# A change to a kernel

A Trainium2 kernel in raw Bass. Each change is traced through the code before it is run; then its result is given, and at the end why.

## The inputs

From the reference program:

~~~python
D_MODEL = 1024
BATCH = 1
SEQ = 512
DEPTH = 2
CHUNK = 64
Q_BLOCK = 128
N_MIXERS = 3
EPS = 1e-6
RET_HEADS = 4
RET_DK = D_MODEL
RET_DV = 2 * D_MODEL
RET_HK = RET_DK // RET_HEADS
RET_HV = RET_DV // RET_HEADS
RET_IN = 2 * RET_DK + 2 * RET_DV
ROPE_BASE = 10000.0
FOX_HEADS = 16
FOX_HD = 64
FOX_W = FOX_HEADS * FOX_HD
FOX_IN = 4 * FOX_W + FOX_HEADS
FOX_FORGET_BIAS = 2.0
GLA_HEADS = 4
GLA_DK = D_MODEL // 2
GLA_DV = D_MODEL
GLA_HK = GLA_DK // GLA_HEADS
GLA_HV = GLA_DV // GLA_HEADS
GLA_RANK = 16
GLA_TAU = 16.0
GLA_IN = 2 * GLA_DK + 2 * GLA_DV + GLA_RANK
MAX_POS_OFFSET = 100000
DEPTH_2 = 1
SB_HEADS = 8
SB_HEAD_DIM = 128
SB_WIDTH = SB_HEADS * SB_HEAD_DIM
SB_BLOCK = 128
GDN_HEADS = 8
GDN_HEAD_DIM = 128
GDN_WIDTH = GDN_HEADS * GDN_HEAD_DIM
GDN_CONV = 4
GDN_CHUNK = 64
PEER_HEADS = 8
PEER_N_KEYS = 128
PEER_N_EXPERTS = PEER_N_KEYS * PEER_N_KEYS
PEER_D_KEY = 256
PEER_HALF = PEER_D_KEY // 2
PEER_TOPK = 16
PEER_TOKEN_BLOCK = 128
def setup_inputs(seed=0):
    out = dict(first_inputs(seed))
    for name, value in second_inputs(seed + 1).items():
        if name != "x":
            out[name + "_2"] = value
    return out
def setup_inputs(seed=0):
    import zlib
    import numpy as np
    out = dict(_drawn_inputs(seed))
    spreads = {}
    factors = {'norm_g': 3.372,
     'fox_b_f': 2.947,
     'fox_q_gain': 8.0,
     'fox_k_gain': 8.0,
     'final_g': 3.359,
     'mix_norm_w_2': 3.047,
     'sb_q_norm_w_2': 26.807,
     'sb_k_norm_w_2': 26.07,
     'gdn_out_norm_w_2': 17.558,
     'ffn_norm_w_2': 26.44}
    for name, (base, spread) in spreads.items():
        noise = np.random.default_rng([zlib.crc32(name.encode()), seed]).standard_normal(out[name].shape)
        drawn = base * np.exp(spread * noise) if base else spread * noise
        out[name] = __import__('jax').numpy.asarray(drawn.astype(out[name].dtype))
    for name, factor in factors.items():
        out[name] = (out[name] * factor).astype(out[name].dtype)
    return out
~~~

## The kernel

This version passes the check below. Parts that the changes do not touch are left out, as marked.

~~~python
import math
from contextlib import ExitStack, contextmanager
import numpy as np
import concourse.bass as bass
import concourse.mybir as mybir
F32 = mybir.dt.float32
F32R = mybir.dt.float32r
BF16 = mybir.dt.bfloat16
I32 = mybir.dt.int32
U32 = mybir.dt.uint32
ALU = mybir.AluOpType
ACT = mybir.ActivationFunctionType
AX = mybir.AxisListType.X
P = 128
S = 512
D = 1024
TT = S // P
KT = D // P
CW = 512
KH = KT // 2
EPS = 1e-6
RET_HEADS, RET_HK, RET_HV, RET_DV = 4, 256, 512, 2048
FOX_HEADS, FOX_HD = 16, 64
SB_HEADS, SB_HD = 8, 128
GDN_HEADS, GDN_HD, CONV = 8, 128, 4
PEER_HEADS, PEER_KEYS, TOPK = 8, 128, 16
NEG = -1.0e30
JOIN_PIECES = 128
JOIN_ROWS = PEER_KEYS * PEER_KEYS * 2 // JOIN_PIECES
C_IDENT = 0
# ... lines 31 to 38 left out
C_SEL = 913
# ... lines 40 to 75 left out
        self.engine, self.sem, self.n, self.base = engine, sem, 0, 0
# ... lines 77 to 89 left out
def build(nc, a, out):
# ... lines 91 to 94 left out
    def sem(name):
        of_stages.append(nc.alloc_semaphore(name))
        return of_stages[-1]
# ... lines 98 to 101 left out
    def sbuf(stack, name, shape, dt=F32, side=None):
        return stack.enter_context(nc.sbuf_tensor(name, shape, dt, side=side))
# ... lines 104 to 110 left out
    roots = cst[:, C_SEL + 1:C_SEL + 1 + TT]
    ident = cst[:, C_IDENT:C_IDENT + P]
    ones = cst[:, C_ONES:C_ONES + P]
    pb = ctx.enter_context(nc.psum_tensor("proj_banks", [P, 4, CW], F32))
    pa = ctx.enter_context(nc.psum_tensor("work_banks", [P, 4, CW], F32))
# ... lines 116 to 128 left out
    def join_rows(sp, pieces=1):
        for piece in range(state["joined"], min(state["joined"] + pieces, JOIN_PIECES)):
            rows = slice(piece // 2 * JOIN_ROWS, (piece // 2 + 1) * JOIN_ROWS)
# ... lines 132 to 195 left out
    def project(pe, first, n, feature_major, act, split_k=False, ready=None):
        g0 = state["g"] + first
        a_hi, a_lo = act
        with rounds(pe, n // 2) as i:
            for slot in range(2):
                opens, closes = not (split_k and slot == 1), not (split_k and slot == 0)
                for h in range(2):
                    pe.wait_ge(w_split[h], i * 2 + (g0 + slot + 2))
                    for t in range(4):
                        if h == 0 and opens:
                            pe.wait_ge(tile_free[t], i * 2 + (g0 + slot + 1))
# ... lines 207 to 240 left out
    def at(i, slot, t, n=1):
        return bass.ds(i * 8 + (slot * 4 + t), n)
    def input_parts(st, tag, tiles, side=None):
# ... lines 244 to 257 left out
    def output_norm(tag, w_src, n, src, then, into, work, gain_row, gate=None, modulated=False, first=None,
# ... lines 259 to 264 left out
        e_ready, root_done, first_root_done, diag_ready = (sem(tag + "on_e_ready"), sem(tag + "on_root"),
# ... lines 266 to 272 left out
        with ExitStack() as st:
# ... lines 274 to 279 left out
            with nc.Block() as block:
# ... lines 281 to 293 left out
                def _(pe):
                    def half_product(c, h, of):
                        opens, closes = not (split_k and c % 2), not (split_k and c % 2 == 0)
                        pe.wait_ge(w_split[h], g0 + c + 2)
                        for t in of:
                            if h == 0 and opens:
                                pe.wait_ge(tile_free[t], g0 + c + 1)
                            for k in range(KH):
# ... lines 302 to 304 left out
                                cols = slice(t * P, (t + 1) * P)
# ... lines 306 to 312 left out
                    def turn(t):
                        pe.wait_ge(diag_ready, t + 1)
# ... lines 315 to 395 left out
                def _(dve):
                    link = Steps(dve, step)
                    def store(c, t):
                        half = c // per_half
                        cols = half_of(half)
# ... lines 401 to 409 left out
                    def offset(t):
                        if first is not None:
                            dve.wait_ge(sq_done, t + 1)
                            nc.vector.tensor_scalar(ss[:, 2, t:t + 1], ss[:, 0, t:t + 1], EPS / D, EPS * EPS,
                                                    ALU.mult, ALU.add).then_inc(e_ready, 1)
                    def scales(t):
# ... lines 416 to 418 left out
                        nc.vector.tensor_scalar_mul(dg[:, t, :], ident, root).then_inc(diag_ready, 1)
# ... lines 420 to 422 left out
                    def keep_low(m):
                        dve.wait_ge(ht_read, m + 1)
                        if modulated:
                            for f in range(4):
                                k, cols = 4 * (m % 2) + f, slice(m // 2 * P, (m // 2 + 1) * P)
# ... lines 428 to 438 left out
                    for c in range(n):
# ... lines 440 to 443 left out
                        if c == 0:
                            dve.wait_ge(inp.ready, tiles)
                            dve.wait_ge(g_loaded, 16)
                            if modulated:
                                dve.wait_ge(shift_full, 1)
                                nc.vector.tensor_copy(shift, pa[:, 0, 0:KT]).then_inc(shift_ready, 1)
                                nc.vector.scalar_tensor_tensor(gain[:, :], gate[:, D:2 * D], 1.0, gain[:, :],
                                                               ALU.add, ALU.mult).then_inc(gain_ready, 1)
# ... lines 452 to 476 left out
                def _(pool):
# ... lines 478 to 482 left out
                    for half in range(2):
                        cols = half_of(half)
# ... lines 485 to 492 left out
    def retention(mod, gate_row, then, right):
# ... lines 494 to 501 left out
        with ExitStack() as st:
            cols = sbuf(st, "mod0_cols", [P, 4 * KT])
# ... lines 504 to 509 left out
            with ExitStack() as st2:
# ... lines 511 to 517 left out
                rows = raw[0][0:4 * KT, 0, 0:P]
                shift, scale = affine[:, 0:KT], affine[:, KT:2 * KT]
# ... lines 520 to 527 left out
                def sums(q):
                    if q < 2:
                        return gate_sum[:, q * CW:(q + 1) * CW]
                    return mod[:, (q - 2) * CW:(q - 1) * CW] if q < 6 else gate_sum[:, (q - 6) * CW:(q - 5) * CW]
# ... lines 532 to 553 left out
                with nc.Block() as block:
                    @block.sync
                    def _(sp):
# ... lines 557 to 567 left out
                        sp.dma_start(rows[0:KT, :], a["c"].rearrange("a (k p) -> (a k) p", p=P)).then_inc(rows_loaded, 16)
# ... lines 569 to 612 left out
                    def _(pe):
# ... lines 614 to 632 left out
                        def scale_columns(half, out_tile):
                            pe.wait_ge(sum_ready, half + 1)
                            for b in range(4):
                                lo = half * CW + b * P
# ... lines 637 to 639 left out
                        def spread_sums(qs):
                            for q in qs:
# ... lines 642 to 645 left out
                                nc.tensor.matmul(pa[:, b, :], ones, sums(q), start=True, stop=True).then_inc(mod_full, 1)
                        pe.wait_ge(cst_loaded, 16)
                        pe.wait_ge(rows_loaded, 48)
                        nc.tensor.transpose(pb[:, 3, 0:4 * KT], rows, ident[0:4 * KT, 0:4 * KT]).then_inc(cols_full, 1)
# ... lines 650 to 669 left out
                    def _(dve):
# ... lines 671 to 693 left out
                        def modulate(k):
                            if k >= 2:
                                dve.wait_ge(h_ready, k - 1)
                            nc.vector.tensor_scalar(tmp[:, k % 2, :], xt[:, k, :], scale[:, k:k + 1], shift[:, k:k + 1],
                                                    ALU.mult, ALU.add).then_inc(tmp_ready, 1)
# ... lines 699 to 718 left out
                        def rotate(c):
                            i, slot = c // 2, c % 2
                            for pair in range(2):
                                lo, hi = 2 * pair, 2 * pair + 1
# ... lines 723 to 725 left out
                                nc.vector.tensor_tensor(t1[:, 2, :], pb[:, lo, :], sin, ALU.mult
                                                        ).then_inc(tile_free[lo], 1)
                                nc.vector.tensor_tensor(t1[:, 3, :], pb[:, hi, :], cos, ALU.mult)
                                nc.vector.tensor_tensor(t1[:, 1, :], pb[:, hi, :], sin, ALU.mult
                                                        ).then_inc(tile_free[hi], 1)
                                dve.wait_ge(tile_free[hi], g0 + c + 2)
# ... lines 732 to 734 left out
                        for counted in tile_full + tile_free + w_split + [first_used]:
                            nc.vector.engine_nop().then_inc(counted, 1)
# ... lines 737 to 768 left out
                        nc.vector.engine_nop().then_inc(early_used, 1)
                        affine_columns(1, pa[:, 0, 0:4], pa[:, 1, 0:4])
                        nc.vector.engine_nop().then_inc(early_used, 1)
# ... lines 772 to 792 left out
                    def _(act):
# ... lines 794 to 804 left out
                        nc.scalar.copy(cols[:, KT:4 * KT], pb[:, 3, KT:4 * KT]).then_inc(cols_ready, 1)
# ... lines 806 to 846 left out
            with ExitStack() as st2:
# ... lines 848 to 853 left out
                with nc.Block() as block:
# ... lines 855 to 945 left out
                    def _(pool):
                        for n in range(RET_HEADS * TT):
                            h, t = n // TT, n % TT
                            pool.wait_ge(nrm_ready, n + 1)
                            cols = slice(h * RET_HV, (h + 1) * RET_HV)
# ... lines 951 to 1007 left out
    def forgetting(mod, gate_row, then, parts, right, right2):
# ... lines 1009 to 1012 left out
        with ExitStack() as st:
# ... lines 1014 to 1026 left out
            with ExitStack() as st2:
# ... lines 1028 to 1048 left out
                with nc.Block() as block:
                    @block.sync
                    def _(sp):
                        sp.dma_start(mod[:, 2 * D:3 * D], gate_row[0].partition_broadcast(P)).then_inc(gate_loaded, 16)
                        sp.wait_ge(cleared, 1)
                        for copy in range(2):
                            cols = slice(32 * copy, 32 * copy + H)
# ... lines 1056 to 1059 left out
                        for half in range(2):
                            rows = slice(half * FOX_HD, (half + 1) * FOX_HD)
# ... lines 1062 to 1076 left out
                    def _(pe):
# ... lines 1078 to 1084 left out
                        def logits(m):
                            pe.wait_ge(scaled, 2 * m + 2)
                            for t in range(TT):
                                width = (t + 1) * P
                                for half in range(2):
                                    rows = slice(half * FOX_HD, (half + 1) * FOX_HD)
# ... lines 1091 to 1213 left out
                    def _(act):
# ... lines 1215 to 1222 left out
                        def roots(group):
# ... lines 1224 to 1279 left out
            with ExitStack() as st2:
# ... lines 1281 to 1284 left out
                def scores_of(half, j):
                    bank = banks[3 * half + min(j, 2)]
                    return bank[:, 2 * P:3 * P] if j == 3 else bank[:, 0:S - j * P]
# ... lines 1288 to 1292 left out
                with nc.Block() as block:
# ... lines 1294 to 1299 left out
                    def _(pe):
                        def scores(m):
                            for j in range(TT):
                                for half in range(2):
                                    rows = slice(half * FOX_HD, (half + 1) * FOX_HD)
# ... lines 1305 to 1378 left out
            output_norm("fox_", then_out, 2, sg, then, parts, (z, gain, trash, gy, dg, ss), a["mix_norm_w_2"][0],
                        gate=mod, first=(a["final_g"], first_gain, y))
        return osb, parts
    def stick_breaking(parts, osb, x_away, then):
# ... lines 1383 to 1387 left out
        with ExitStack() as st:
# ... lines 1389 to 1395 left out
            with ExitStack() as st2:
# ... lines 1397 to 1400 left out
                with nc.Block() as block:
# ... lines 1402 to 1455 left out
                    def _(act):
# ... lines 1457 to 1473 left out
                        for c in range(n):
                            split_second(high, c)
                            if c == 0:
                                for t in range(TT):
                                    nc.scalar.activation(x[:, t, :], final_normed[:, t, :], ACT.Copy,
                                                         scale=roots[:, t:t + 1]).then_inc(x_scaled, 1)
# ... lines 1480 to 1486 left out
                            for t in range(TT if c >= 4 else 0):
                                act.wait_ge(tile_full[t], g0 + c + 2)
                                nc.scalar.copy(v[:, t, (c - 4) * CW:(c - 3) * CW], pb[:, t, :]).then_inc(tile_free[t], 1)
# ... lines 1490 to 1496 left out
            with ExitStack() as st2:
# ... lines 1498 to 1511 left out
                def of_tile(tile_, h, j, first=0):
                    lo = first_of[bank_of[j]] + col_of[j]
# ... lines 1514 to 1516 left out
                with nc.Block() as block:
# ... lines 1518 to 1643 left out
                    def _(pool):
# ... lines 1645 to 1651 left out
                        def sums_so_far(h):
                            for n, j in enumerate((2, 1)):
# ... lines 1654 to 1656 left out
                                nc.gpsimd.tensor_tensor(of_tile(soft, h, j, 1), of_tile(soft, h, j, 1),
                                                        of_tile(soft, h, j + 1), ALU.add).then_inc(acc_ready, 1)
# ... lines 1659 to 1664 left out
    def delta_inputs(parts, qkv, sc, sig, osb, o_away, z_away, then):
# ... lines 1666 to 1669 left out
        with ExitStack() as st:
# ... lines 1671 to 1699 left out
            with nc.Block() as block:
# ... lines 1701 to 1771 left out
                def _(dve):
# ... lines 1773 to 1803 left out
                    def convolve(c, tiles):
                        for t in tiles:
# ... lines 1806 to 1808 left out
                            for tap in range(CONV):
# ... lines 1810 to 1816 left out
                                else:
                                    nc.vector.scalar_tensor_tensor(acc[:, t, :], shifted, wcol, acc[:, t, :],
                                                                   ALU.mult, ALU.add).then_inc(acc_ready, 1)
# ... lines 1820 to 1836 left out
                def _(act):
# ... lines 1838 to 1842 left out
                    nc.scalar.activation(sc[:, :, 1, :], ba[:, :, 0:GDN_HEADS].rearrange("p t h -> p h t"), ACT.Exp,
                                         scale=-1.0).then_inc(e_ready, 1)
# ... lines 1845 to 1851 left out
                    def gate_silu(c, tiles):
                        for t in tiles:
# ... lines 1854 to 1857 left out
                            nc.scalar.nop().then_inc(acc_used, 1)
                    def roots(group):
# ... lines 1860 to 1873 left out
                    for t in range(4):
                        nc.scalar.nop().then_inc(acc_used, 1)
                    act.wait_ge(log_scale_set, 1)
                    for c in range(n):
# ... lines 1878 to 1889 left out
                        for t in range(4):
                            act.wait_ge(tile_full[t], g0 + c + 2)
                            if c < QKV:
# ... lines 1893 to 1897 left out
                                nc.scalar.nop().then_inc(tile_free[t], 1)
                            else:
# ... lines 1900 to 1902 left out
                                nc.scalar.nop().then_inc(tile_free[t], 1)
            stage_end(n)
        return z_put
    def delta_rule(qkv, sc, sig, osb, z_put):
        H, LV, HG = GDN_HEADS, 7, 4
        NG = H // HG
# ... lines 1909 to 1917 left out
        with ExitStack() as st:
# ... lines 1919 to 1938 left out
            with nc.Block() as block:
# ... lines 1940 to 1997 left out
                def _(pe):
# ... lines 1999 to 2069 left out
                    def new_values(n):
                        c, h = n // H, n % H
                        if c == 0:
                            pe.wait_ge(inv_ready, nth(NG - 1, LV - 1, HG - 1) if n else nth(NG - 1, LV - 1, 0))
# ... lines 2074 to 2111 left out
                def _(dve):
# ... lines 2113 to 2154 left out
                    def corrected(n):
                        c, h = n // H, n % H
                        dve.wait_ge(ks_full, n - H + 1)
                        nc.vector.scalar_tensor_tensor(u[:, h, :], pa[:, n % 3, 0:P], sc[:, h, 4, c:c + 1], vb(h, c),
                                                       ALU.mult, ALU.add).then_inc(u_ready, 1)
                    def next_state(n):
# ... lines 2161 to 2165 left out
                        elif c + 1 < TT:
                            nc.vector.scalar_tensor_tensor(su[:, h, :], su[:, h, :], sc[:, h, 0, c:c + 1], added,
                                                           ALU.mult, ALU.add).then_inc(state_ready, 1)
# ... lines 2169 to 2333 left out
    def merge(sig, osb, osb_tile, right, ogt, x_from, then):
# ... lines 2335 to 2368 left out
        branch("sb_branch_", osb, w_sb, w_gdn, lambda i, slot, t: nc.vector.tensor_tensor(
            sig[:, 4 * slot + t, :], sig[:, 4 * slot + t, :], pb[:, t, :], ALU.mult))
        osb_tile.close()
        link = Steps(nc.vector, mstep)
        def add(i, slot, t):
            m = 4 * slot + t
            link(nc.vector.tensor_tensor(sig[:, KT + m, :], sig[:, KT + m, :], pb[:, t, :], ALU.mult))
            return nc.vector.tensor_tensor(sig[:, m, :], sig[:, m, :], sig[:, KT + m, :], ALU.add)
        branch("gdn_branch_", ogt, w_gdn, w_out, add)
# ... lines 2378 to 2386 left out
    def peer(st, parts, right, h3, spare, x_away, h_away):
        assert state["joined"] == JOIN_PIECES
        n = 2 * D // CW
        H, NQ, HK, GE = PEER_HEADS, 2 * PEER_HEADS, PEER_HEADS * TOPK, 4
        PRE = 16
        SETS = PRE // GE
        NG = HK // GE
        HALF = HK // 2
        eidx = sbuf(st, "eidx", [P, TT, HK], I32)
        gate = sbuf(st, "egate", [P, TT, HK])
# ... lines 2397 to 2405 left out
        partf = sbuf(st, "peer_partf", [P, HALF])
        i12f = sbuf(st, "peer_if", [P, H, TOPK])
        hot = sbuf(st, "peer_hot", [P, HALF, TOPK])
        ef = sbuf(st, "peer_ef", [P, 2, HALF])
        den = sbuf(st, "peer_den", [P, 2, H // 2])
# ... lines 2411 to 2421 stand in the diff
                out=to, out_offset=None, in_=joined,
                in_offset=bass.IndirectOffsetOnAxis(ap=eidx[:, t, k:k + 1].bitcast(U32), axis=0))
        def top16(values, scratch, out_v, out_i):
            link(nc.vector.max(out_v[:, 0:8], values))
            nc.vector.max_index(out_i[:, 0:8], out_v[:, 0:8], values)
# ... lines 2427 to 2432 left out
        def top_pairs(h):
            link(nc.vector.tensor_tensor(cand[:, :].rearrange("p (i j) -> p i j", i=TOPK),
                                         v12[:, 2 * h, :].unsqueeze(2).broadcast_to([P, TOPK, TOPK]),
                                         v12[:, 2 * h + 1, :].unsqueeze(1).broadcast_to([P, TOPK, TOPK]), ALU.add))
# ... lines 2437 to 2441 left out
        def experts(t, first, heads=4):
            hs, n_of = slice(first, first + heads), heads * TOPK
            last = nc.vector.tensor_tensor(
                gate[:, t, first * TOPK:first * TOPK + n_of].rearrange("p (h k) -> p h k", k=TOPK),
# ... lines 2446 to 2451 left out
            for table, (shift, op) in enumerate(((4, ALU.logical_shift_right), (TOPK - 1, ALU.bitwise_and))):
                link(nc.vector.tensor_scalar(part[:, 0:n_of], flat, shift, None, op))
                link(nc.vector.tensor_copy(partf[:, 0:n_of], part[:, 0:n_of]))
                link(nc.vector.tensor_tensor(
                    hot[:, 0:n_of, :], partf[:, 0:n_of].unsqueeze(2).broadcast_to([P, n_of, TOPK]),
                    cst[:, C_IOTA:C_IOTA + TOPK].unsqueeze(1).broadcast_to([P, n_of, TOPK]), ALU.is_equal))
                hot4 = hot[:, 0:n_of, :].rearrange("p (h k) i -> p h k i", k=TOPK)
                link(nc.vector.tensor_tensor(hot4, hot4, by_head[:, :, table, :].unsqueeze(2)
                                             .broadcast_to([P, heads, TOPK, TOPK]), ALU.mult))
                link(nc.vector.tensor_reduce(ef[:, table, 0:n_of], hot[:, 0:n_of, :], AX, ALU.add))
            link(nc.vector.scalar_tensor_tensor(ef[:, 0, 0:n_of], ef[:, 0, 0:n_of], float(PEER_KEYS), ef[:, 1, 0:n_of],
                                                ALU.mult, ALU.add))
            nc.vector.tensor_copy(eidx[:, t, first * TOPK:first * TOPK + n_of], ef[:, 0, 0:n_of]).then_inc(eidx_ready, 1)
        def softmax(t, half):
            nc.vector.wait_ge(e_ready, 2 * t + half + 1)
            g3 = gate[:, t, half * HALF:(half + 1) * HALF].rearrange("p (h k) -> p h k", k=TOPK)
            link(nc.vector.tensor_reduce(den[:, 0, :], g3, AX, ALU.add))
            link(nc.vector.reciprocal(den[:, 1, :], den[:, 0, :]))
            link(nc.vector.tensor_tensor(g3, g3, den[:, 1, :].unsqueeze(2).broadcast_to([P, 4, TOPK]), ALU.mult))
        def exponentials(t, half):
            nc.scalar.wait_ge(top_ready, 2 * t + half + 1)
            part_of = gate[:, t, half * HALF:(half + 1) * HALF]
            nc.scalar.activation(part_of, part_of, ACT.Exp).then_inc(e_ready, 1)
        gelu_done, coef_ready, diag_ready, v_used, y_added = (
            sem("gelu_done"), sem("coef_ready"), sem("diag_ready"), sem("v_used"),
            sem("y_added"))
        dot_done, h_placed = sem("dot_done"), sem("peer_h_placed")
        x_back = [sem(f"x_back{t}") for t in range(TT)]
        out_stored = [sem(f"out_stored{t}") for t in range(TT)]
        LAST = TT * NG - 1
        SEGMENTS = ((0, 2), (2, 4))
        with ExitStack() as st2:
            kt_ = sbuf(st2, "peer_keys_t", [P, NQ, P])
        right.close()
        split_tiles.close()
        with ExitStack() as st2:
            over_split = sbuf(st2, "rows_over_split", [P, 8, D], side="right")
            over_parts = sbuf(st2, "rows_over_parts", [P, 8, D], side="right")
            qt = spare[:, 0:4, :]
            keys = ur0[:, 0:NQ * P // D, :].rearrange("p j (q n) -> p (j q) n", n=P)
# ... lines 2492 to 2507 stand in the diff
                    return flat((ur0[:, 0:2, :], ur0[:, 2:4, :], spare[:, 4:8, :], h3[:, 0:2, :], h3[:, 2:4, :])[slot])
# ... lines 2509 to 2525 stand in the diff
                @block.sync
                def _(sp):
                    sp.dma_start(keys[:, 0:H, :], a["peer_keys1_2"][0].rearrange("h n d -> n h d")
                                 ).then_inc(k1_loaded, 16)
                    sp.dma_start(keys[:, H:NQ, :], a["peer_keys2_2"][0].rearrange("h n d -> n h d")
# ... lines 2531 to 2538 left out
                    sp.dma_start(xr[:, :], h_away[:, 0, :]).then_inc(h_loaded[0], 16)
                    for t in range(TT):
                        sp.wait_ge(h_placed, 2 * t + 2)
                        if t + 1 < TT:
                            sp.dma_start(xr[:, :], h_away[:, t + 1, :]).then_inc(h_loaded[t + 1], 16)
                            sp.wait_ge(h_placed, 2 * t + 4)
                        sp.dma_start(xr[:, :], x_away[:, t, :]).then_inc(x_back[t], 16)
                        sp.wait_ge(y_added, t + 1)
                        sp.dma_start(out[0, t * P:(t + 1) * P, :], xr[:, :]).then_inc(out_stored[t], 16)
                        sp.wait_ge(out_stored[t], 16)
                @block.tensor
                def _(pe):
                    def scores(c):
                        for t in range(TT):
# ... lines 2553 to 2564 stand in the diff
                    for b in range(4):
                        for f in range(4):
                            last = nc.tensor.transpose(pa[:, b, f * P:(f + 1) * P], keys[:, 4 * b + f, :], ident)
                        last.then_inc(kt_full, 1)
                    project_half(pe, 0, 1, parts)
                    for c in range(1, n):
# ... lines 2571 to 2591 stand in the diff
                        if c == 1:
                            experts(0, 0, 1)
                        if c + 1 < n:
                            split_next(low, c)
                        if c:
                            top_head(0, 2 * c - 1)
                        if c == 1:
                            experts(0, 1, 1)
# ... lines 2600 to 2625 stand in the diff
                        for half in range(2):
                            cols = slice(half * CW, (half + 1) * CW)
# ... lines 2628 to 2635 stand in the diff
                            if g == NG // 2 and t + 1 < TT:
                                place_rows(t + 1)
                            if t * NG + g == LAST:
                                for segment, (lo, hi) in enumerate(SEGMENTS):
# ... lines 2640 to 2648 stand in the diff
                                    experts(0, 4)
                                elif g == 7:
                                    softmax(0, 1)
                                continue
                            k, j = divmod(t * NG + g - 8, NG // 2)
# ... lines 2654 to 2657 left out
                            if t_of < TT:
                                if j % 4 < 2:
                                    top_keys(t_of, h, j % 4)
                                elif j % 4 == 2:
                                    top_pairs(h)
                                else:
                                    experts(t_of, h, 1)
                            weights_of(t, g)
                            if t and g == 1:
                                add_rows(t - 1)
# ... lines 2668 to 2673 stand in the diff
                            for b in range(4):
                                act.wait_ge(kt_full, b + 1)
                                nc.scalar.copy(kt_[:, 4 * b:4 * b + 4, :],
                                               pa[:, b, :].rearrange("p (f c) -> p f c", f=4)).then_inc(kt_read, 1)
                        if c == n - 1:
                            exponentials(0, 0)
                        if c:
# ... lines 2681 to 2700 stand in the diff
                            if n_of == LAST:
                                for segment, (lo, hi) in enumerate(SEGMENTS):
                                    act.wait_ge(dot_done, n_of * GE + (PRE + hi))
                                    nc.scalar.activation(coef[:, g % SETS, lo:hi], dots[:, g % SETS, lo:hi], ACT.Gelu
                                                         ).then_inc(gelu_done, 1)
                                    act.wait_ge(coef_ready, n_of + 1 + segment)
                                    diagonals(n_of, lo, hi)
                                continue
                            if n_of == 6:
# ... lines 2710 to 2717 stand in the diff
                def _(pool):
                    pool.wait_ge(eidx_ready, 1)
                    pool.wait_ge(rows_joined, 16 * JOIN_PIECES)
# ... lines 2721 to 2744 stand in the diff
    with ctx:
        gate_row = nc.dram_tensor("gate_row", [1, D], F32, kind="Internal").ap()
        z_away = nc.dram_tensor("z_away", [P, TT, D], F32, kind="Internal").ap()
        o_away = nc.dram_tensor("o_away", [P, SB_HEADS, S], F32, kind="Internal").ap()
        h_away = nc.dram_tensor("h_away", [P, TT, D], F32, kind="Internal").ap()
# ... lines 2750 to 2757 left out
        with ExitStack() as st:
            sig = sbuf(st, "sig", [P, 2 * KT, S])
            with ExitStack() as st2:
                qkv = sbuf(st2, "gdn_qkv", [P, 3 * GDN_HEADS, S])
                sc = sbuf(st2, "gdn_cols", [P, GDN_HEADS, 5, TT])
# ... lines 2763 to 2792 left out
~~~

## The check

Each version is built for the chip and then run in the instruction-level simulator with its race detector on. The run must end, and the outputs must be finite and agree with the reference within bounds. A version can fail by a data race, a semaphore race, a deadlock, NaN or inf, wrong values, a read of memory that it has not written, or a refusal by the build. The simulator fills memory that was never written with NaN and refuses most reads of bytes that still belong to an earlier tile.

## Change 1, to the kernel above

~~~diff
--- before.py
+++ after.py
@@ -2411,11 +2411,17 @@
         sc_ready, tstep, top_ready, e_ready, eidx_ready = (sem("peer_sc_ready"), sem("peer_tstep"),
                                                            sem("peer_top_ready"), sem("peer_e_ready"),
                                                            sem("peer_eidx_ready"))
+        EARLY = 2
+        ALONE = 13
+        h_scaled = sem("peer_h_scaled")
         x_put, h_put = sem("peer_x_put"), sem("peer_h_put")
         h_loaded = [sem(f"peer_h_loaded{t}") for t in range(TT)]
         pair_loaded = [[sem(f"pair_loaded{s}_{b}") for b in range(GE)] for s in range(SETS)]
         ur0 = sbuf(st, "u_rows_first", [P, 4, D])
         xr = sbuf(st, "x_row", [P, D])
+        dots = sbuf(st, "dots", [P, SETS, GE])
+        coef = sbuf(st, "coef", [P, SETS, GE])
+        diag_early = hot[:, :, :].rearrange("p k i -> p (k i)").rearrange("p (g e n) -> p g e n", g=EARLY, e=GE)
         link = Steps(nc.vector, tstep)
         def gather_pair(to, t, k):
             return nc.gpsimd.indirect_dma_start(
@@ -2492,16 +2498,26 @@
             k1_loaded, k2_loaded, kt_full, kt_read, s_full = (sem("keys1_loaded"), sem("keys2_loaded"),
                                                               sem("keys_t_full"), sem("keys_t_read"),
                                                               sem("peer_s_full"))
-            dots = sbuf(st2, "dots", [P, SETS, GE])
-            coef = sbuf(st2, "coef", [P, SETS, GE])
             diag = spare[:, 0:4, :].rearrange("p s (e n) -> p s e n", e=GE)
+            def diag_of(n_of, e):
+                return diag_early[:, n_of, e, :] if n_of < EARLY else diag[:, n_of % SETS, e, :]
             def hp(t):
                 return (pb[:, 0:2, :] if t % 2 else pa[:, 2:4, :]).rearrange("p b n -> p (b n)")
             def sums(t, half):
                 return pb[:, 2 + half, :] if t % 2 else pa[:, half, :]
-            def pair(s, e):
+            def slot_of(n):
+                if n < ALONE:
+                    return n
+                if n < PRE + GE:
+                    return n - ALONE if n < ALONE + GE else n - GE
+                return slot_of((n - GE) % PRE + GE)
+            used, use_of = [0] * PRE, []
+            for n_ in range(TT * HK):
+                used[slot_of(n_)] += 1
+                use_of.append(used[slot_of(n_)])
+            def pair(n):
                 flat = lambda ap: ap.rearrange("p b n -> p (b n)")
-                slot = s * GE + e
+                slot = slot_of(n)
                 if slot in (7, 8):
                     return flat(raw[slot - 7][:, :, :])
                 if slot < 5:
@@ -2509,17 +2525,19 @@
                 return flat((x[:, 0:2, :], x[:, 2:4, :], None, None, over_split[:, 2:4, :], over_split[:, 6:8, :],
                              over_parts[:, 0:2, :], over_parts[:, 4:6, :], over_parts[:, 2:4, :],
                              over_parts[:, 6:8, :], over_split[:, 0:2, :])[slot - 5])
-            def u_row(s, e):
-                return pair(s, e)[:, 0:D]
-            def v_row(s, e):
-                return pair(s, e)[:, D:2 * D]
+            def u_row(n):
+                return pair(n)[:, 0:D]
+            def v_row(n):
+                return pair(n)[:, D:2 * D]
+            def loaded_sem(n):
+                return pair_loaded[slot_of(n) // GE][slot_of(n) % GE]
             with nc.Block() as block:
                 def weigh(pe, t, g):
                     for e in range(GE):
                         pe.wait_ge(diag_ready, (t * NG + g) * GE + e + 1)
                         for half in range(2):
-                            last = nc.tensor.matmul(sums(t, half), diag[:, g % SETS, e, :],
-                                                    v_row(g % SETS, e)[:, half * CW:(half + 1) * CW],
+                            last = nc.tensor.matmul(sums(t, half), diag_of(t * NG + g, e),
+                                                    v_row((t * NG + g) * GE + e)[:, half * CW:(half + 1) * CW],
                                                     start=(g == 0 and e == 0),
                                                     stop=(g == NG - 1 and e == GE - 1))
                         last.then_inc(v_used, 1)
@@ -2553,12 +2571,14 @@
                             if t == 0:
                                 for f in range(4):
                                     pe.wait_ge(tile_free[f], state["g"] + c + 2)
-                            pe.wait_ge(kt_read, 4) if c == 0 else pe.wait_ge(sc_ready, 4 * (c - 1) + t + 1)
+                            pe.wait_ge(kt_read, 4) if c == 0 and t < 2 else pe.wait_ge(sc_ready, 4 * c + t - 1)
                             for f in range(4):
                                 m = 4 * c + f
-                                last = nc.tensor.matmul(pa[:, t, f * P:(f + 1) * P], qt[:, f, t * P:(t + 1) * P],
+                                last = nc.tensor.matmul(pa[:, 2 + t % 2, f * P:(f + 1) * P], qt[:, f, t * P:(t + 1) * P],
                                                         kt_[:, (m % 2) * H + m // 2, :], start=True, stop=True)
                             last.then_inc(s_full, 1)
+                    for e in range(PRE):
+                        nc.tensor.nop().then_inc(v_used, 1)
                     project_half(pe, 0, 0, parts)
                     pe.wait_ge(k1_loaded, 16)
                     pe.wait_ge(k2_loaded, 16)
@@ -2571,21 +2591,43 @@
                         project_half(pe, c, 0, parts, tiles=range(0, 2))
                         scores(c - 1)
                         project_half(pe, c, 0, parts, tiles=range(2, 4))
+                        if c == n - 1:
+                            weigh(pe, 0, 0)
                         project_half(pe, c, 1, parts)
+                    weigh(pe, 0, 1)
                     scores(n - 1)
-                    for e in range(PRE):
-                        nc.tensor.nop().then_inc(v_used, 1)
                     for t in range(TT):
                         if t >= 2:
                             pe.wait_ge(y_added, t - 1)
-                        for g in range(NG):
+                        for g in range(EARLY if t == 0 else 0, NG):
                             weigh(pe, t, g)
                 @block.vector
                 def _(dve):
+                    def scores_of(t, g, rows=(0, GE), by=None):
+                        for e in range(*rows):
+                            n_of = (t * NG + g) * GE + e
+                            dve.wait_ge(loaded_sem(n_of), 16 * use_of[n_of])
+                            nc.vector.tensor_tensor_reduce(
+                                out=u_row(n_of), in0=u_row(n_of), in1=hp(t) if by is None else by,
+                                scale=1.0, scalar=0.0, op0=ALU.mult, op1=ALU.add,
+                                accum_out=dots[:, g % SETS, e:e + 1]).then_inc(dot_done, 1)
+                    def weights_of(t, g, lo=0, hi=GE, segment=0):
+                        dve.wait_ge(gelu_done, t * NG + g + 1 + segment)
+                        nc.vector.tensor_tensor(coef[:, g % SETS, lo:hi], coef[:, g % SETS, lo:hi],
+                                                gate[:, t, g * GE + lo:g * GE + hi], ALU.mult).then_inc(coef_ready, 1)
+                    for e in range(PRE):
+                        nc.vector.engine_nop().then_inc(dot_done, 1)
                     for c in range(n):
                         split_second(low, c)
                         if c == n - 1:
                             softmax(0, 0)
+                            dve.wait_ge(h_loaded[0], 16)
+                            nc.vector.tensor_scalar_mul(xr[:, :], xr[:, :], roots[:, 0:1]).then_inc(h_scaled, 1)
+                            dve.wait_ge(h_scaled, 1)
+                            for g in range(EARLY):
+                                scores_of(0, g, by=xr[:, :])
+                            for g in range(EARLY):
+                                weights_of(0, g)
                         if c:
                             dve.wait_ge(sc_ready, 4 * (c - 1) + 1)
                             top_head(0, 2 * c - 2)
@@ -2600,26 +2642,18 @@
                         if c == n - 2:
                             experts(0, 2, 2)
                     dve.wait_ge(sc_ready, 4 * n)
-                    def scores_of(t, g, rows=(0, GE)):
-                        for e in range(*rows):
-                            dve.wait_ge(pair_loaded[g % SETS][e], 16 * ((t * NG + g) // SETS + 1))
-                            nc.vector.tensor_tensor_reduce(
-                                out=u_row(g % SETS, e), in0=u_row(g % SETS, e), in1=hp(t),
-                                scale=1.0, scalar=0.0, op0=ALU.mult, op1=ALU.add,
-                                accum_out=dots[:, g % SETS, e:e + 1]).then_inc(dot_done, 1)
                     def place_rows(t):
                         dve.wait_ge(h_loaded[t], 16)
                         if t >= 2:
                             dve.wait_ge(dot_done, PRE + (t - 1) * NG * GE)
                         for half in range(2):
                             cols = slice(half * CW, (half + 1) * CW)
-                            nc.vector.tensor_scalar_mul(hp(t)[:, cols], xr[:, cols], roots[:, t:t + 1]
-                                                        ).then_inc(h_placed, 1)
+                            if t:
+                                nc.vector.tensor_scalar_mul(hp(t)[:, cols], xr[:, cols], roots[:, t:t + 1]
+                                                            ).then_inc(h_placed, 1)
+                            else:
+                                nc.vector.tensor_copy(hp(t)[:, cols], xr[:, cols]).then_inc(h_placed, 1)
                         dve.wait_ge(h_placed, 2 * t + 2)
-                    def weights_of(t, g, lo=0, hi=GE, segment=0):
-                        dve.wait_ge(gelu_done, t * NG + g + 1 + segment)
-                        nc.vector.tensor_tensor(coef[:, g % SETS, lo:hi], coef[:, g % SETS, lo:hi],
-                                                gate[:, t, g * GE + lo:g * GE + hi], ALU.mult).then_inc(coef_ready, 1)
                     def add_rows(t):
                         dve.wait_ge(v_used, PRE + (t + 1) * NG * GE)
                         dve.wait_ge(x_back[t], 16)
@@ -2628,8 +2662,6 @@
                             last = nc.vector.tensor_tensor(xr[:, cols], xr[:, cols],
                                                            sums(t, half), ALU.add)
                         last.then_inc(y_added, 1)
-                    for e in range(PRE):
-                        nc.vector.engine_nop().then_inc(dot_done, 1)
                     place_rows(0)
                     for t in range(TT):
                         for g in range(NG):
@@ -2640,9 +2672,11 @@
                                     scores_of(t, g, (lo, hi))
                                     weights_of(t, g, lo, hi, segment)
                                 continue
-                            scores_of(t, g)
+                            if t or g >= EARLY:
+                                scores_of(t, g)
                             if t == 0 and g < 8:
-                                weights_of(t, g)
+                                if g >= EARLY:
+                                    weights_of(t, g)
                                 if g in (1, 3):
                                     top_head(0, 6 + g // 2)
                                 elif g == 5:
@@ -2668,6 +2702,14 @@
                     add_rows(TT - 1)
                 @block.scalar
                 def _(act):
+                    def diagonals(n_of, lo=0, hi=GE):
+                        for e in range(lo, hi):
+                            nc.scalar.activation(diag_of(n_of, e), ident, ACT.Copy,
+                                                 scale=coef[:, n_of % SETS, e:e + 1]).then_inc(diag_ready, 1)
+                    def coefficients(n_of):
+                        act.wait_ge(dot_done, n_of * GE + (PRE + GE))
+                        nc.scalar.activation(coef[:, n_of % SETS, :], dots[:, n_of % SETS, :], ACT.Gelu
+                                             ).then_inc(gelu_done, 1)
                     for c in range(n):
                         split_second(high, c)
                         if c == 0:
@@ -2681,20 +2723,22 @@
                             for t in range(TT):
                                 act.wait_ge(s_full, 4 * (c - 1) + t + 1)
                                 nc.scalar.copy(sc[:, t, 4 * c - 4:4 * c, :],
-                                               pa[:, t, :].rearrange("p (f c) -> p f c", c=P)).then_inc(sc_ready, 1)
+                                               pa[:, 2 + t % 2, :].rearrange("p (f c) -> p f c", c=P)).then_inc(sc_ready, 1)
                         if c + 1 < n:
                             split_next(high, c)
+                        else:
+                            for n_of in range(EARLY):
+                                coefficients(n_of)
+                            for n_of in range(EARLY):
+                                act.wait_ge(coef_ready, n_of + 1)
+                                diagonals(n_of)
                         for t in range(4):
                             act.wait_ge(tile_full[t], state["g"] + c + 2)
                             nc.scalar.copy(qt[:, t, :], pb[:, t, :]).then_inc(tile_free[t], 1)
                     for t in range(TT):
                         act.wait_ge(s_full, 4 * (n - 1) + t + 1)
                         nc.scalar.copy(sc[:, t, 4 * n - 4:4 * n, :],
-                                       pa[:, t, :].rearrange("p (f c) -> p f c", c=P)).then_inc(sc_ready, 1)
-                    def diagonals(n_of, lo=0, hi=GE):
-                        for e in range(lo, hi):
-                            nc.scalar.activation(diag[:, n_of % SETS, e, :], ident, ACT.Copy,
-                                                 scale=coef[:, n_of % SETS, e:e + 1]).then_inc(diag_ready, 1)
+                                       pa[:, 2 + t % 2, :].rearrange("p (f c) -> p f c", c=P)).then_inc(sc_ready, 1)
                     for t in range(TT):
                         for g in range(NG):
                             n_of = t * NG + g
@@ -2710,8 +2754,9 @@
                                 exponentials(0, 1)
                             elif n_of > 8 and n_of % (NG // 2) == 8 and n_of // (NG // 2) < 2 * TT - 1:
                                 exponentials(*divmod(n_of // (NG // 2) + 1, 2))
-                            act.wait_ge(dot_done, n_of * GE + (PRE + GE))
-                            nc.scalar.activation(coef[:, g % SETS, :], dots[:, g % SETS, :], ACT.Gelu).then_inc(gelu_done, 1)
+                            if n_of < EARLY:
+                                continue
+                            coefficients(n_of)
                             act.wait_ge(coef_ready, n_of + 1)
                             diagonals(n_of)
                 @block.gpsimd
@@ -2721,24 +2766,22 @@
                     freed = {3: (h_put, 16), 5: (x_put, 16), 7: (w_split[0], state["g"] + n + 1),
                              8: (w_split[1], state["g"] + n + 1), 9: (first_used, state["g"] + n + 1),
                              13: (tile_full[3], state["g"] + n + 1)}
-                    for g in range(SETS):
-                        for e in range(GE):
-                            if g * GE + e in freed:
-                                pool.wait_ge(*freed[g * GE + e])
-                            gather_pair(pair(g, e), 0, g * GE + e).then_inc(pair_loaded[g][e], 16)
-                    for g in range(SETS, LAST + 1):
-                        if g == NG // 8:
-                            pool.wait_ge(eidx_ready, 2)
-                        elif g == NG // 4:
-                            pool.wait_ge(eidx_ready, 3)
-                        elif g == NG // 2:
-                            pool.wait_ge(eidx_ready, 4)
-                        elif g > NG // 2 and g % 4 == 0:
-                            pool.wait_ge(eidx_ready, 4 + g // 4 - NG // 4 + 1)
-                        for e in range(GE):
-                            pool.wait_ge(v_used, g * GE + (e + 1))
-                            gather_pair(pair(g % SETS, e), g // NG, (g % NG) * GE + e
-                                        ).then_inc(pair_loaded[g % SETS][e], 16)
+                    for k in range(TT * HK):
+                        g = k // GE
+                        if k % GE == 0:
+                            if g == NG // 8:
+                                pool.wait_ge(eidx_ready, 2)
+                            elif g == NG // 4:
+                                pool.wait_ge(eidx_ready, 3)
+                            elif g == NG // 2:
+                                pool.wait_ge(eidx_ready, 4)
+                            elif g > NG // 2 and g % 4 == 0:
+                                pool.wait_ge(eidx_ready, 4 + g // 4 - NG // 4 + 1)
+                        if use_of[k] > 1:
+                            pool.wait_ge(v_used, PRE + k + 1 - (ALONE if k < PRE + GE else PRE))
+                        elif slot_of(k) in freed:
+                            pool.wait_ge(*freed[slot_of(k)])
+                        gather_pair(pair(k), k // HK, k % HK).then_inc(loaded_sem(k), 16)
             stage_end(n)
     then_out = columns(a["fox_w_out"][0])
     ret_in_src = columns(a["ret_w_in"][0])
~~~

### Trace

1. The diff in order.
 - Setup: `EARLY = 2`, `ALONE = 13` and semaphore `h_scaled` are added. `dots` and `coef` move from `st2` to `st`. `diag_early` aliases `hot`.
 - Slots: `diag_of`, `slot_of`, `use_of`, `pair(n)` and `loaded_sem` replace the `(s, e)` indexing.
 - PE: `scores` uses banks `pa[2 + t % 2]` with new `sc_ready` waits. The `v_used` nops move to the front. `weigh(0,0)` and `weigh(0,1)` run in and after chunk 3.
 - DVE: helpers and the `dot_done` nops move up. At c=3, `xr` is scaled in place and two groups are scored and weighted. `place_rows(0)` becomes a copy.
 - ACT: `diagonals` and `coefficients` move up, with early use at c=3.
 - Pool: one loop over 512 gathers.

2. Shapes. `hot` is 64×16 = 1024 floats per partition, and `g=2, e=4` leaves n=128, so `diag_of` gives [P,128]. `n = 2*1024//512 = 4`, NG = 32, LAST = 127. `dots` and `coef` are 64 B each.

3. Why might the move of `dots` and `coef` matter? `kt_` is allocated in a first `st2` that closes before the second opens, so formerly both could sit on `kt_`'s bytes. DVE now writes `dots` before `scores(3)` reads `kt_`. In `st` they are live below `kt_`, so the overlap is gone. `kt_` shifts by about 128 B; the total cannot be formed from the printed lines.

4. Slot map. n=0..12 use slots 0..12; 13..16 use 0..3; 17..19 use 13..15; 20 maps to slot_of(4)=4, 28 to 12, 29 to slot_of(13)=0, 32 to 3, 33 to slot_of(17)=13, 35 to 15, 36 to 4. From 20 on the previous user is k-16; for 13..16 it is k-13.

5. Pool waits. At k=13, `v_used` must reach 16+14-13=17, so expert 0 is consumed. At k=16 it is 20, expert 3. At k=20 it is 21, the fifth real increment, expert 4. At k=511 it is 512, so expert 495 is done. Each matches step 4. k=17 has use 1 and slot 13, so it takes the `tile_full[3]` wait; 18 and 19 follow it on the queue. k=9 takes `first_used`, and 10 to 12 follow, the same slots as before.

6. Semaphore reuse: can gather 13 fill the count that DVE awaits for gather 0? Gather 13 follows expert 0's matmul, which follows `diag_ready`, `coef_ready` and DVE's wait for 16. Only one gather per semaphore is in flight, and `use_of[13]` = 2 gives 32.

7. Index readiness. `experts(0,0,1)`, `(0,1,1)`, `(0,2,2)` and `(0,4)` give `eidx_ready` 1 to 4. Pool waits 2 at k=16, 3 at k=32, 4 at k=64: heads 1, 2 and 4. Right.

8. Score banks. For c=0, t=0 and 1 wait on `kt_read` 4, so all four key banks have been read. t=2 waits `sc_ready` 1 and t=3 waits 2, the copies of t=0 and t=1. For c=1, t=0 waits 3, chunk 0's t=2. For c=3, t=3 waits 14, t=1's copy. ACT reads the same `2 + t % 2`. PE blocks at `scores(0)` t=2 for ACT's c=1 copy, which needs only `s_full` 1, already sent.

9. Does `weigh(0, ...)` collide in PSUM? `sums(0, half)` is `pa` bank 0 or 1, no longer used by scores; the last reads there precede `kt_read` 4. Projection is in `pb` and scores in banks 2 and 3, so the group opened by g=0, e=0 survives until g=31.

10. Chunk 3, followed for a deadlock. DVE: `split_second(low,3)`, then `softmax(0,0)`, needing ACT's `exponentials(0,0)`, itself after `top_ready` from heads 0 to 3 at c=2. ACT then copies scores as `s_full` reaches 9..12; PE issues `scores(2)` before `weigh(0,0)`, waiting for at most `sc_ready` 10. Gathers 0..7 need `h_put`, `x_put` and `w_split[0]` at g+5, the count chunk 3's first-half projection needs, so it does not depend on an early weigh. DVE brings `dot_done` to 24; ACT waits 20 and 24; `gelu_done` 1 and 2 release `weights_of`; `coef_ready` 1 and 2 release eight diagonals. PE takes four, projects half 1 (both splits already issued), takes four, then `scores(3)` after ACT's `qt` copies. No cycle in printed lines.

11. `h_loaded[0]` is now awaited at c=3. The SP lines before that load are partly left out. The printed load of `xr` needs no `h_placed`, but what SP waits for just ahead cannot be seen.

12. `xr`: the scaling is in place, `h_scaled` 1 is awaited, and it is multiplied as SBUF `in1`. Both inputs start at partition 0, so the quadrant hazard described in the Trainium skill's VectorE page does not arise. `place_rows(0)` copies without a second `roots` factor; t≥1 keeps the factor. SP overwrites `xr` only after `h_placed` 2, and DVE has by then waited `gelu_done` 2, so the early reads are complete. `hp(0)` is banks 2 and 3, written after `sc_ready` 16.

13. `hot` before the diagonals: the last `experts` is at c=2, its reduction goes through `link`, and ACT writes only after `coef_ready`. Is `hot` scratch for `top_head` at c=3 or at g=1, 3? Those scratch lines are left out; the visible users are in `experts`.

14. `hot` after the diagonals: `experts(0,4)` runs at g=5, after `scores_of(0,5)`. That waits for gather 23, for which Pool awaited `v_used` 24, eight real increments: all of groups 0 and 1. PE's last read of `diag_early` is therefore ordered before DVE's write.

15. The later diagonals lie on `spare[:,0:4]`, which is also `qt`. Group 2 is written in ACT's main loop, after `s_full` 16. Group 6 reuses group 2's place: its gathers 24..27 awaited `v_used` 25..28, experts 8..11. Groups 4 and 5 meet no earlier diagonal.

16. Counts. `dot_done` and `v_used` each get 16 nops first, and every consumer adds PRE. A PE nop signals early, but real increments come on matmuls, as the Trainium skill's PSUM page requires. In the main loops g<2 is skipped once on PE, DVE and ACT, while `top_head(0,6)` at g=1 still runs. `dots[0]` at g=4 is rewritten after `gelu_done` passed 4.

17. Gate values: `softmax(0,0)` covers gate columns 0..63; early groups use 0..7. Its last operation is linked, and `gelu_done` lies between it and the read.

18. Weighing: no printed line shows a fault. The riskiest access is `diag_early` over `hot`, closed by `use_of[23] > 1` with `v_used` 24 before `experts(0,4)`. Residual doubt lies in SP's unseen waits, unseen scratch and 128 B of space. The forecast is a pass.

Verdict before the run: it passes the check (chance of passing: 85 in 100).

### Result

The version passed the check. It also gave the right result on a Trainium2 chip.

## Why change 1 passed

A near version read memory that it had not written, or went out of bounds:

~~~text
RuntimeError: Attempt to read data for sbuf tensor peer_keys_t (id: 116) accessed memory that's potentially conflicting with
  - diag_early (line 103, 
~~~

From that version to this one:

~~~diff
--- before.py
+++ after.py
@@ -2420,4 +2420,7 @@
         ur0 = sbuf(st, "u_rows_first", [P, 4, D])
         xr = sbuf(st, "x_row", [P, D])
+        dots = sbuf(st, "dots", [P, SETS, GE])
+        coef = sbuf(st, "coef", [P, SETS, GE])
+        diag_early = hot[:, :, :].rearrange("p k i -> p (k i)").rearrange("p (g e n) -> p g e n", g=EARLY, e=GE)
         link = Steps(nc.vector, tstep)
         def gather_pair(to, t, k):
@@ -2496,7 +2499,4 @@
                                                               sem("keys_t_full"), sem("keys_t_read"),
                                                               sem("peer_s_full"))
-            dots = sbuf(st2, "dots", [P, SETS, GE])
-            coef = sbuf(st2, "coef", [P, SETS, GE])
-            diag_early = sbuf(st2, "diag_early", [P, EARLY, GE, P])
             diag = spare[:, 0:4, :].rearrange("p s (e n) -> p s e n", e=GE)
             def diag_of(n_of, e):
~~~

The easiest break is an early diagonal over the transposed keys. `kt_` (`peer_keys_t`) belongs to the first `ExitStack`, which closes before the second opens, so a default-side buffer allocated in the second can receive its bytes. `kt_` is still read by the last `scores(n - 1)`, and this change puts ACT's `diagonals` and PE's `weigh(pe, 0, 1)` before that read.

The near version had `diag_early = sbuf(st2, "diag_early", [P, EARLY, GE, P])`, 4096 B per partition, in the second stack. Its message names the pair itself: a read of `peer_keys_t` conflicting with `diag_early`.

Here `diag_early` is a view of `hot`, exactly 4096 B, and `hot`, `dots` and `coef` all come from `st`. They are live while `kt_` is allocated, so they cannot share its bytes. The rule comes from the code's stack lifetimes and the message: a closed stack's bytes may be given away while its tensor is still read.

The alias brings its own lifetime. `hot` is next written by `experts(0, 4)`, after `scores_of(0, 5)` waits for gather 23. Pool issued that gather after `v_used` 24, that is 16 nops and the eight early experts.

The trace in hindsight. The forecast was right. Step 3 decided the lifetime question: it saw that the bytes of `kt_` could be handed out while `scores(3)` still reads them, but tested only `dots` and `coef`. The trace never put the same question to `diag_early`, the tensor in the message; it only checked the alias over `hot`, in steps 13, 14 and 18. Steps 11 and 13 rested on left-out lines (SP's earlier waits, `top_head` scratch), and step 3 could form no space total. The pass settles these for the simulator and the build: the space fits, and neither a deadlock nor a conflict over `hot` appeared. The correct result on a chip agrees.

To carry over. When a change makes a buffer live earlier, compare its allocation stack with every tensor of an already closed stack that is still read afterwards. If it becomes an alias instead, find the wait before the host buffer's next write.
